# A change to a kernel

A Trainium2 kernel in Tile for eight cores. Each change is traced through the code before it is run; then its result is given, and at the end why.

## The inputs

From the reference program:

~~~python
D_MODEL = 1024
BATCH = 1
SEQ = 256
DEPTH = 2
GRID_W = 64
CTX_LEN = 256
NA_HEADS = 8
NA_HEAD_DIM = 64
NA_KH = 8
NA_KW = 16
NA_W = NA_HEADS * NA_HEAD_DIM
MLA_HEADS = 8
MLA_NOPE = 64
MLA_ROPE = 32
MLA_V = 64
MLA_Q_LORA = 256
MLA_KV_LORA = 128
MLA_OUT_W = MLA_HEADS * MLA_V
ROPE_THETA = 10000.0
Q_BLOCK = 128
MIX_W = NA_W + MLA_OUT_W
IN_COLS = 3 * NA_W + MLA_Q_LORA + MLA_KV_LORA + MLA_ROPE
SPLITS = [NA_W, 2 * NA_W, 3 * NA_W, 3 * NA_W + MLA_Q_LORA, 3 * NA_W + MLA_Q_LORA + MLA_KV_LORA]
POOL_WINDOWS = (2, 4, 8, 16)
POOL_GROUPS = len(POOL_WINDOWS)
POOL_GROUP = D_MODEL // POOL_GROUPS
FFN_DIM = 2816
N_EXPERTS = 8
TOP_K = 2
EXPERT_DIM = 3584
N_ATTN_LAYERS = (DEPTH + 1) // 2
N_POOL_LAYERS = DEPTH // 2
DEEPNORM_ALPHA = (2 * DEPTH) ** 0.25
DEEPNORM_BETA = (8 * DEPTH) ** -0.25
LN_EPS = 1e-5
RMS_EPS = 1e-6
kernel_name = 'hybrid_na_mla_pool_moe_trunk'
~~~

## The kernel

This version passes the check below. Parts that the changes do not touch are left out, as marked.

~~~python
import numpy as np
import ml_dtypes
import concourse.bass as bass
from concourse import mybir
F32 = mybir.dt.float32
BF = mybir.dt.bfloat16
I32 = mybir.dt.int32
U32 = mybir.dt.uint32
ACT = mybir.ActivationFunctionType
ALU = mybir.AluOpType
AX = mybir.AxisListType
ALL = ("core_a", "core_b", "hbm")
GROUPS = [list(range(8))]
ALPHA = 4 ** 0.25
# ... lines 15 to 30 left out
def _tables():
# ... lines 32 to 57 left out
    for q in range(256):
        qc = q % 64
        st = min(max(qc - 8, 0), 48)
        for k in range(256):
            if not (st <= k % 64 < st + 16):
                mask[q, k] = BIG
    mask = mask.reshape(2, 128, 256).transpose(1, 0, 2)
    cnt = np.zeros((8, 4, 32), np.float32)
    for g, w in enumerate((2, 4, 8, 16)):
        h = w // 2
        lo = np.clip(t - h, 0, 256)
        hi = np.clip(t + h, 0, 256)
        cnt[:, g, :] = (1.0 / (hi - lo)).reshape(8, 32)
    return tq, tk, fold, mask, cnt
def _norm_t(nc, i, ptiles, sums, pst, sb, ident, pT):
    p = ptiles[i]
    ri = sb([128, 1])
    nc.vector.reciprocal(ri[:], sums[i][:])
    nc.vector.tensor_scalar(out=p[:], in0=p[:], scalar1=ri[:], scalar2=None, op0=ALU.mult)
    ptp = pst([128, 4, 128], BF)
    for kt in range(4):
        nc.tensor.transpose(ptp[:, kt, :], p[:, 128 * kt:128 * kt + 128], ident[:])
    dst = pT[:, i // 2, :, 128 * (i % 2):128 * (i % 2) + 128]
    if i % 2:
        nc.scalar.copy(dst, ptp[:])
    else:
        nc.vector.tensor_copy(dst, ptp[:])
def kernel(tc, ins, outs):
# ... lines 86 to 89 left out
    ident_d = nc.inline_tensor(np.eye(128).astype(bf), name="ident")
    flip_d = nc.inline_tensor(np.ascontiguousarray(np.eye(128)[::-1]).astype(bf), name="flip")
    tq_d = nc.inline_tensor(tq_np, name="tq")
    tk_d = nc.inline_tensor(tk_np, name="tk")
    fold_d = nc.inline_tensor(fold_np, name="fold")
    mask_d = nc.inline_tensor(np.ascontiguousarray(mask_np).astype(bf), name="namask")
# ... lines 96 to 102 stand in the diff
        tc.sbuf_pool(name="const", bufs=1) as cp,
        tc.sbuf_pool(name="bw", bufs=1) as bp,
        tc.sbuf_pool(name="work", bufs=1) as kp,
        tc.sbuf_pool(name="moe", bufs=3) as ep,
        tc.tile_pool(name="ps", bufs=8, space=bass.MemoryType.PSUM) as ps,
        tc.manual_schedule(engines={mybir.EngineType.SP, mybir.EngineType.Activation, mybir.EngineType.DVE, mybir.EngineType.PE}),
    ):
        pid = nc.partition_id()
        uid = [0]
        early = tc.sbuf_pool(name="early", bufs=1)
        wp = early.__enter__()
        cur = [wp]
        def sb(shape, dt=F32, pool=None, name=None):
            uid[0] += 1
            return (pool or cur[0]).tile(shape, dt, name=name or f"t{uid[0]}")
# ... lines 118 to 129 stand in the diff
        nc.scalar.dma_start(out=cT[:, 0:1], in_=ins["c"].rearrange("a p -> p a"))
        nc.scalar.dma_start(out=cT[:, 1:2], in_=ins["c_ctx"][:].rearrange("(p a) -> p a", a=1))
        m0 = wp.tile([128, 2048], BF, name="m0")
# ... lines 133 to 137 left out
        ident = cp.tile([128, 128], BF, name="ident_s")
        ld(out=ident[:], in_=ident_d[:])
# ... lines 140 to 145 left out
        tkt = cp.tile([64, 64], F32, name="tkt")
        ld(out=tkt[:], in_=tk_d[bass.ds(pid, 1), :, :].rearrange("a p f -> p (a f)"))
        fold = cp.tile([64, 128], F32, name="fold_s")
# ... lines 149 to 157 left out
        def then(out_, in_):
            us = 2 * int(np.prod(out_.shape)) / 330e3
            steps.append((us, out_, in_))
        def release(us, after=None):
            if after is not None:
                jk = sb([1, 1], after.dtype, pool=kp)
                ld(out=jk[:], in_=after)
            while steps and us > 0:
                c, o_, i_ = steps.pop(0)
                ld(out=o_, in_=i_)
                us -= c
# ... lines 169 to 186 left out
        for t in range(2):
            for a_ in range(2):
                src = bass.AP(rb_, (6 - 2 * t + a_) * 31 - 48, [[1, 64], [31, 4], [1, 64]])
                then(nab[64 * a_:64 * a_ + 64, t, :].rearrange("p (a b) -> p a b", a=4), src)
        flip = cp.tile([128, 128], BF, name="flip_s")
# ... lines 192 to 206 left out
        cnt = cp.tile([128, 128], F32, name="cnt_s")
# ... lines 208 to 214 left out
        rw = bp.tile([128, 8, 8], BF, name="rw", offset=23552)
        then(rw[:], ins["moe_router"][0].rearrange("(k p) e -> p k e", p=128))
        tri = cp.tile([128, 128], BF, name="tri_s")
# ... lines 218 to 224 stand in the diff
        io512 = cp.tile([128, 512], F32, name="io512_s")
        then(io512[:], io512_d[:].to_broadcast([128, 512]))
        lnr = cp.tile([128, 2, 128], BF, name="lnr")
        for i, nm in enumerate(("ln2_g", "ln2_b")):
            then(lnr[:, i, :], ins[nm][1:2, bass.ds(pid * 128, 128)].to_broadcast([128, 128]))
        grow, brow = lnr[:, 0, :], lnr[:, 1, :]
        def load_expert(e):
            if e == 5:
                wgu = bp.tile([128, 2, 8, 448], BF, name="wgu5", offset=0)
                wd = bp.tile([128, 4, 1024], BF, name="wd5", offset=14336)
            else:
                pool_e = lp if e in (3, 4) else ep
# ... lines 237 to 243 stand in the diff
                    then(wgu[:, i, 4 * hf:4 * hf + 4, :], src[:, 4 * hf:4 * hf + 4, :])
            dsrc = ins["moe_w_down"][0, e]
            for t in range(3):
                then(wd[:, t, :], dsrc[128 * t:128 * t + 128, :])
            then(wd[64:128, 3, :], dsrc[384:448, :])
        for e in range(3):
            load_expert(e)
        ones = cp.tile([128, 128], BF, name="ones")
        nc.vector.memset(ones[:], 1.0)
        onesm = cp.tile([128, 3, 128], BF, name="onesm")
        for i, n in enumerate((1024, 256, 128)):
            nc.vector.memset(onesm[:, i, :], 1.0 / n)
        zer = cp.tile([128, 512], BF, name="zer")
        nc.gpsimd.memset(zer[:], 0.0)
        onesf = cp.tile([128, 8], F32, name="onesf")
        nc.vector.memset(onesf[:], 1.0)
        eps6 = cp.tile([128, 1], F32, name="eps6")
        nc.vector.memset(eps6[:], 1e-6)
        th = sb([128, 2])
        nc.scalar.activation(th[:], cT[:], ACT.Exp, scale=-1.0)
        nc.vector.tensor_scalar(out=th[:], in0=th[:], scalar1=1.0, scalar2=None, op0=ALU.add)
        nc.vector.reciprocal(th[:], th[:])
        sf = sb([128, 2])
        nc.vector.tensor_tensor(sf[:], th[:], cT[:], ALU.mult)
        s4 = sb([128, 4], BF)
        nc.vector.tensor_copy(s4[:, 0:2], sf[:])
        nc.vector.tensor_tensor(s4[:, 2:4], sf[:], s4[:, 0:2], ALU.subtract)
        pm = pst([128, 16, 4])
# ... lines 272 to 274 left out
        nc.scalar.copy(pmS[:], pm[:, :, 2:4])
# ... lines 276 to 279 left out
        release(6.5, after=e1[0:1, 0:1])
# ... lines 281 to 283 left out
        xo = kp.tile([128, 8, 64], BF, name="xo")
# ... lines 285 to 287 left out
        mb = sb([128, 96], pool=kp)
# ... lines 289 to 292 left out
        def lnp(i, l):
            return par[:, 16 * i + 8 * l:16 * i + 8 * l + 8]
# ... lines 295 to 304 left out
        def bc(v, n=32):
            return v.unsqueeze(2).to_broadcast([128, 8, n])
# ... lines 307 to 309 left out
        for s in range(2):
            sl = slice(32 * s, 32 * s + 32)
# ... lines 312 to 314 left out
        for s in range(2):
            sl = slice(32 * s, 32 * s + 32)
# ... lines 317 to 333 left out
        for m in range(2):
            nc.scalar.activation(sq[:, 32 * m:32 * m + 32], pq[m], ACT.Square)
        nc.scalar.activation(sq[:, 64:128], pkv, ACT.Square)
        pss = pst([128, 96])
# ... lines 338 to 342 left out
        nc.scalar.activation(rs[:], rs[:], ACT.Exp, scale=-0.5)
        trk = sb([64, 64])
        nc.vector.tensor_tensor(trk[:], pkr, tkt[:], ALU.mult)
        lat = sb([128, 192])
        pfold = pst([128, 64])
        mm(pfold[:], lhsT=fold[:], rhs=trk[:], start=True, stop=True)
        nc.scalar.copy(lat[:, 128:192], pfold[:])
        for m in range(2):
            nc.vector.scalar_tensor_tensor(lat[:, 32 * m:32 * m + 32], pq[m], gqk[:, m:m + 1], rs[:, 0:32], ALU.mult, ALU.mult)
        nc.vector.scalar_tensor_tensor(lat[:, 64:128], pkv, gqk[:, 2:3], rs[:, 32:96], ALU.mult, ALU.mult)
        e2 = sb([128, 384], BF)
        nc.vector.tensor_copy(e2[:, 0:192], lat[:])
        nc.vector.tensor_tensor(e2[:, 192:384], lat[:], e2[:, 0:192], ALU.subtract)
        xT = wp.tile([128, 8, 512], BF, name="xT")
        for t in range(4):
            px = pst([128, 8, 128], BF)
            for k in range(8):
                nc.tensor.transpose(px[:, k, :], xtok[:, t, 128 * k:128 * k + 128], ident[:])
            if t == 1:
                nc.scalar.copy(xT[:, :, 128 * t:128 * t + 128], px[:])
            else:
                nc.vector.tensor_copy(xT[:, :, 128 * t:128 * t + 128], px[:])
# ... lines 365 to 371 stand in the diff
                if k == 6:
                    nc.gpsimd.tensor_scalar(out=hT[:, k, sl], in0=xT[:, k, sl], scalar1=md[:, s, 8 + k:9 + k],
                                            scalar2=md[:, s, k:k + 1], op0=ALU.mult, op1=ALU.add)
                elif k % 4 == 3:
                    nc.scalar.activation(hT[:, k, sl], xT[:, k, sl], ACT.Identity,
                                         scale=md[:, s, 8 + k:9 + k], bias=md[:, s, k:k + 1])
                else:
                    nc.vector.tensor_scalar(out=hT[:, k, sl], in0=xT[:, k, sl], scalar1=md[:, s, 8 + k:9 + k],
                                            scalar2=md[:, s, k:k + 1], op0=ALU.mult, op1=ALU.add)
# ... lines 381 to 384 left out
        pqa = pst([64, 256])
        for k in range(8):
            mm(pqa[:], lhsT=wna[:, k, 0, :], rhs=hT[:, k, 256:512], start=(k == 0), stop=(k == 7))
        pka = pst([64, 512])
# ... lines 389 to 394 left out
        pqm = pst([128, 256])
# ... lines 396 to 401 left out
        pkn = pst([64, 512])
# ... lines 403 to 425 left out
        for t in range(2):
            sl = slice(128 * t, 128 * t + 128)
# ... lines 428 to 454 left out
        def s_trans(i, eng):
# ... lines 456 to 458 left out
            dst = pT[:, i // 2, :, 128 * (i % 2):128 * (i % 2) + 128]
            if eng == "act":
                nc.scalar.copy(dst, ptp[:])
            else:
                nc.vector.tensor_copy(dst, ptp[:])
        def s_pv(h):
            v = (va, vb)[h]
            sl = slice(64 * h, 64 * h + 64)
            for kt in range(4):
                mm(po[sl, :], lhsT=v[:, kt, :], rhs=pT[:, h, kt, :], start=(kt == 0), stop=(kt == 3))
# ... lines 469 to 472 left out
        nc.scalar.copy(va[:], pva[:])
# ... lines 474 to 479 left out
        nc.scalar.copy(vb[:], pvb[:])
# ... lines 481 to 488 left out
        prS = sb([128, 80])
        nc.scalar.copy(prS[:], pr[:, :, 2])
        e1b = sb([128, 80])
# ... lines 492 to 497 stand in the diff
        s_pv(1)
        nc.vector.tensor_copy(oT[64:128, :], po[64:128, :])
        mv = sb([128, 80], pool=kp)
        def modv(l, ch):
            o = ch * 8 - 16 if l == 0 else 32 + ch * 8
# ... lines 503 to 518 stand in the diff
                for h in range(2):
                    inc += cc.remote_dma_broadcast_einops(yr_[h][:], ya[h][:].rearrange("p d f t -> p d (f t)"), remote_sem=r,
                                                          rearrange="R P S F -> S P R F")
# ... lines 522 to 546 stand in the diff
            st = sb([128, 32], name="ln_st")
# ... lines 548 to 574 stand in the diff
        mid = tc.sbuf_pool(name="mid", bufs=1, reuse_waits="tile")
# ... lines 576 to 584 stand in the diff
        gps = sb([128, 8], pool=kp)
# ... lines 586 to 597 stand in the diff
        for c in range(3):
            rows = 128 if c < 2 else 96
            pgu = pst([128, 2, 256])
            for i, w in enumerate((fg, fu)):
                for k in range(8):
                    mm(pgu[0:rows, i, :].rearrange("p (r t) -> p r t", r=8), lhsT=w[:, k, 128 * c:128 * c + rows], rhs=hv[:, k, :, :],
                       start=(k == 0), stop=(k == 7))
            t = sb([128, 256], BF, name="glu_t")
            nc.scalar.activation(t[0:rows, :], pgu[0:rows, 0, :], ACT.Silu)
            nc.vector.tensor_tensor(hid[0:rows, c, :], t[0:rows, :], pgu[0:rows, 1, :], ALU.mult)
        nc.scalar.preload_act_table_set("natural_log_exp_and_others")
        yps = ytiles()
        for f in range(8):
# ... lines 611 to 627 stand in the diff
        nc.scalar.copy(hx[:, :, 40:48], hal4[:, bass.ds(pid + 2, 1), :, 0:8].rearrange("p a f t -> p (a f) t"))
        sw = [sb([128, 8, 48]) for _ in range(4)]
        nc.vector.tensor_tensor(sw[0][:, :, 0:47], hx[:, :, 0:47], hx[:, :, 1:48], ALU.add)
        nc.vector.tensor_tensor(sw[1][:, 2:8, 0:45], sw[0][:, 2:8, 0:45], sw[0][:, 2:8, 2:47], ALU.add)
        nc.vector.tensor_tensor(sw[2][:, 4:8, 0:41], sw[1][:, 4:8, 0:41], sw[1][:, 4:8, 4:45], ALU.add)
        nc.vector.tensor_tensor(sw[3][:, 6:8, 0:33], sw[2][:, 6:8, 0:33], sw[2][:, 6:8, 8:41], ALU.add)
        av = sb([128, 8, 32])
        for g, st in enumerate((7, 6, 4, 0)):
            ci = cnt[:, 32 * g:32 * g + 32].unsqueeze(1).to_broadcast([128, 2, 32])
            nc.vector.tensor_tensor(av[:, 2 * g:2 * g + 2, :], sw[g][:, 2 * g:2 * g + 2, st:st + 32], ci, ALU.mult)
        mix = sb([128, 8, 32], BF)
        nc.vector.tensor_tensor(mix[:], av[:], hx[:, :, 8:40], ALU.subtract)
        py = pst([128, 8, 32])
        for g in range(4):
            for o in range(2):
# ... lines 643 to 649 stand in the diff
        nc.vector.tensor_tensor(h2l[:], h2[:], h2h[:], ALU.subtract)
        mid.__exit__(None, None, None)
        mt = tc.sbuf_pool(name="mt", bufs=1, reuse_waits="tile")
        mp = mt.__enter__()
        cur[0] = mp
        plT = pst([8, 64])
        for k in range(8):
            for i, hh in enumerate((h2h, h2l)):
                mm(plT[:, 32 * i:32 * i + 32], lhsT=rw[:, k, :], rhs=hh[:, k, :], start=(k == 0 and i == 0), stop=(k == 7),
                   skip_group_check=True)
        lT = sb([8, 2, 16, 2])
        nc.vector.tensor_copy(lT[:].rearrange("e i p j -> e (i p j)"), plT[:])
        h2s = sb([16, 2, 1024], BF)
        pht = [pst([16, 1024], BF) for _ in range(2)]
        plg = pst([16, 2, 8])
# ... lines 665 to 719 stand in the diff
        mm(prk[:, 0:8], lhsT=tri[:], rhs=msk[:, 0:8], start=True, stop=True)
        mm(prk[:, 8:16], lhsT=tri[:], rhs=msk[:, 8:16], start=True, stop=False)
        mm(prk[:, 8:16], lhsT=ones[:], rhs=msk[:, 0:8], start=False, stop=True)
        cnti = sb([1, 8], I32)
        nc.vector.tensor_scalar(out=cnti[:], in0=prk[0:1, 16:24], scalar1=48.0, scalar2=None, op0=ALU.max)
        rks = sb([128, 16])
        nc.vector.tensor_tensor(rks[:], prk[:, 0:16], msk[:], ALU.mult)
        ysl = mp.tile([128, 8, 768], BF, name="ysl", bufs=1)
        hse = [mp.tile([128, 8, 256], BF, name=f"hse{b}", bufs=1) for b in range(2)]
        hid2 = [mp.tile([128, 4, 256], BF, name=f"hid2{b}", bufs=1) for b in range(2)]
# ... lines 730 to 739 stand in the diff
        off = sb([128, 9])
        nc.vector.memset(off[:, 0:1], 0.0)
        nc.vector.tensor_tensor_scan(off[:, 1:9], onesf[:, 0:8], nb[:], 0.0, ALU.mult, ALU.add)
        offi = sb([1, 8], I32)
        nc.vector.tensor_copy(offi[:], off[0:1, 0:8])
        pos = sb([128, 2, 8])
        nc.vector.tensor_tensor(pos[:], prk[:, 0:16].rearrange("p (j e) -> p j e", j=2),
                                off[:, 0:8].unsqueeze(1).to_broadcast([128, 2, 8]), ALU.add)
        nc.gpsimd.tensor_tensor(pos[:], pos[:], msk[:].rearrange("p (j e) -> p j e", j=2), ALU.mult)
        yps.append(pst([128, 2, 256]))
        ET = mybir.EngineType
# ... lines 751 to 763 stand in the diff
            for b in bs:
                for f in range(2):
                    for j in range(2):
                        mm(pgu[b][:, f, :].shape_from_register(spe), lhsT=h2t[:, j, 256 * b + 128 * f:256 * b + 128 * f + 128],
                           rhs=st[:, j, :].shape_from_register(spe), start=(j == 0), stop=(j == 1))
                nc.scalar.activation(hse[e % 2][:, 2 * b:2 * b + 2, :].shape_from_register(sac), pgu[b][:].shape_from_register(sac), ACT.Copy)
        def gate_up(e, spe):
            for c in range(4):
                lo, c0 = (0, 128 * c) if c < 3 else (64, 320)
                for i in range(2):
                    for k in range(8):
# ... lines 775 to 782 stand in the diff
                    mm(yps[f // 2][:, f % 2, :].shape_from_register(spe), lhsT=wts[e][1][:, c, 128 * f:128 * f + 128],
                       rhs=hid2[e % 2][:, c, :].shape_from_register(spe), start=(c == 0 and f % 2 == 0), stop=(c == 3), skip_group_check=True)
        def y_out(e):
            if e == 0:
                o_d = o_a = 0
            else:
                o_d = rload(offi[0:1, e:e + 1], ET.DVE, 0, 512)
                o_a = rload(offi[0:1, e:e + 1], ET.Activation, 0, 512)
# ... lines 791 to 796 stand in the diff
            for q in range(2):
                for r in range(8):
# ... lines 799 to 804 stand in the diff
        for e in range(8):
            if e + 1 < 8:
                select(e + 1)
            gate_up(e, sp[e][0])
            if e == 7:
                nc.scalar.preload_act_table_set("natural_log_exp_and_others")
            if e + 1 < 8:
                sp[e + 1] = counts(e + 1)
                gather_e(e + 1, *sp[e + 1], range(3))
            down(e, sp[e][0], 0)
# ... lines 815 to 843 stand in the diff
            for j in range(2):
                nc.tensor.transpose(pG[:, q, 128 * j:128 * j + 128], gsl[:, j, 128 * q:128 * q + 128], ident[:])
# ... lines 846 to 870 stand in the diff
        nc.vector.tensor_reduce(tot[:], ssr[:].rearrange("p r f -> p f r"), AX.X, ALU.add)
        nc.vector.tensor_scalar(out=tot[:], in0=tot[:], scalar1=1.0 / 1024.0, scalar2=None, op0=ALU.mult)
        msq = sb([128, 2])
        nc.vector.tensor_tensor(msq[:], tot[:, 0:2], tot[:, 0:2], ALU.mult)
        rstd = sb([128, 2])
        nc.vector.scalar_tensor_tensor(rstd[:], tot[:, 2:4], 1e-5, msq[:], ALU.add, ALU.subtract)
        nc.scalar.activation(rstd[:], rstd[:], ACT.Ln)
        nc.scalar.activation(rstd[:], rstd[:], ACT.Exp, scale=-0.5)
        xf = sb([128, 2, 128], BF)
        for j in range(2):
            nc.vector.scalar_tensor_tensor(rt[:, j, :], rt[:, j, :], tot[:, j:j + 1], grow[:], ALU.subtract, ALU.mult)
        for j in range(2):
            nc.vector.scalar_tensor_tensor(xf[:, j, :], rt[:, j, :], rstd[:, j:j + 1], brow[:], ALU.mult, ALU.add)
        xr = mp.tile([128, 2, 8, 128], BF, name="xr", bufs=1)
        gather(xf[:], "R p j f -> S p j R f", xr[:])
        nc.sync.dma_start(out=out[0].rearrange("(p j) f -> p j f", j=2), in_=xr[:].rearrange("p j r f -> p j (r f)"))
        mt.__exit__(None, None, None)
        late.__exit__(None, None, None)
~~~

## The check

Each version is built for the chip and then run in the instruction-level simulator with its race detector on. The run must end, and the outputs must be finite and agree with the reference within bounds. A version can fail by a data race, a semaphore race, a deadlock, NaN or inf, wrong values, a read of memory that it has not written, or a refusal by the build. The simulator fills memory that was never written with NaN and refuses most reads of bytes that still belong to an earlier tile. Tile gives a tile its slot at its first write; tiles of one tag take their slots in the order in which the code first writes them, while other ready work may be reordered; a deadlock over slots is found when the kernel is built. The race detector takes semaphore waits and drains, with what follows from them, as order. Queue order serves between TensorE's matmuls and transposes, except in the row-tile case below; on another engine it does not order a compute instruction's write after an earlier compute instruction's read, whatever the distance. It also counts as data races, when nothing orders them, two engines on one PSUM bank and 32-partition quadrant, reads included; two matmuls from different row tiles of one tiling mode into one bank and quadrant; and two Pool instructions in which different Q7 cores both read or both write the same 16 partitions, the cores being counted from each operand's start partition. A wait on an engine's compute instruction covers its earlier compute instructions. Most reads of SBUF or PSUM bytes last written under another tensor's name are refused, padding included.

## Change 1, to the kernel above

~~~diff
--- before.py
+++ after.py
@@ -96,7 +96,7 @@
     cnt_d = nc.inline_tensor(np.ascontiguousarray(np.broadcast_to(cnt_np.reshape(8, 1, 128), (8, 128, 128))), name="cnt")
     tri_d = nc.inline_tensor(np.triu(np.ones((128, 128))).astype(bf), name="tri")
     id8_d = nc.inline_tensor(np.eye(8, dtype=np.float32), name="id8")
-    io8_d = nc.inline_tensor(np.tile(np.arange(8, dtype=np.float32), (16, 1)), name="io8")
+    io8_d = nc.inline_tensor(np.tile(np.arange(8, dtype=np.float32), (128, 1)), name="io8")
     io256_d = nc.inline_tensor(np.arange(1, 257).astype(bf).reshape(1, 256), name="io256")
     io512_d = nc.inline_tensor(np.arange(1, 513, dtype=np.float32).reshape(1, 512), name="io512")
     with (
@@ -118,12 +118,19 @@
         def pst(shape, dt=F32):
             return ps.tile(shape, dt, name="g")
         mm = nc.tensor.matmul
-        def gather(send, pat, recv, alltoall=False):
+        def gather(send, pat, recv, alltoall=False, mid=None):
             with tc.collective(replica_groups=GROUPS, shared_outs=[recv], sems=1) as cc:
                 (r,) = cc.sems
                 kw = {"rearrange": pat} if alltoall else {"repeat": pat}
                 inc = cc.remote_dma_broadcast_einops(recv, send, remote_sem=r, **kw)
+                if mid is not None:
+                    mid()
                 cc.wait_inc(r, inc, acquire=[recv])
+        def warm(n):
+            if n:
+                wt = pst([128, 512])
+                for _ in range(n):
+                    mm(wt[:], lhsT=ones[:], rhs=zer[:], start=True, stop=True)
         ld = nc.sync.dma_start
         nc.scalar.preload_act_table_set("natural_log_exp_and_others")
         cT = sb([128, 2], BF)
@@ -218,7 +225,7 @@
         then(tri[:], tri_d[:])
         id8 = cp.tile([8, 8], F32, name="id8_s")
         then(id8[:], id8_d[:])
-        io8 = cp.tile([16, 8], F32, name="io8_s")
+        io8 = cp.tile([128, 8], F32, name="io8_s")
         then(io8[:], io8_d[:])
         io256 = cp.tile([128, 256], BF, name="io256_s")
         then(io256[:], io256_d[:].to_broadcast([128, 256]))
@@ -237,7 +244,7 @@
                 wgu = pool_e.tile([128, 2, 8, 448], BF, name="wgu")
                 wd = pool_e.tile([128, 4, 1024], BF, name="wd")
             wts[e] = (wgu, wd)
-            nc.gpsimd.memset(wd[0:64, 3, :], 0.0)
+            nc.vector.memset(wd[0:64, 3, :], 0.0)
             for i, nm in enumerate(("moe_w_gate", "moe_w_up")):
                 src = ins[nm][0, e].rearrange("(k p) c -> p k c", p=128)
                 for hf in range(2):
@@ -365,7 +372,7 @@
         hT = wp.tile([128, 8, 512], BF, name="hT")
         lg = sb([128, 8, 384], BF)
         gather(e2[:], "R p f -> S p R f", lg[:])
-        release(18.0, after=e2[0:1, 383:384])
+        release(11.5, after=e2[0:1, 383:384])
         for s in range(2):
             for k in range(8):
                 sl = slice(256 * (1 - s), 256 * (1 - s) + 256)
@@ -492,6 +499,7 @@
         nc.vector.tensor_tensor(e1b[:], pr[:, :, 0], prS[:], ALU.add)
         e1br = sb([128, 8, 80], pool=kp)
         gather(e1b[:], "R p f -> S p R f", e1br[:])
+        release(4.0, after=e1b[0:1, 0:1])
         s_pv(0)
         s_trans(3, "act")
         nc.vector.tensor_copy(oT[0:64, :], po[0:64, :])
@@ -503,16 +511,17 @@
             return mv[:, o:o + 8]
         def ytiles():
             return [pst([128, 2, 256]) for _ in range(4)]
-        def rs_send(yps, us):
+        def rs_send(yps, us, gv):
             ya = [cur[0].tile([128, 8, 4, 32], BF, name=f"ysend{h}") for h in range(2)]
             yr_ = [cur[0].tile([128, 8, 128], BF, name=f"yrecv{h}") for h in range(2)]
             for b in range(4):
                 src = yps[b][:].rearrange("p f (d t) -> p d f t", d=8)
                 dst = ya[b // 2][:, :, 2 * (b % 2):2 * (b % 2) + 2, :]
                 if b % 2:
-                    nc.scalar.copy(dst, src)
+                    for f in range(2):
+                        nc.scalar.activation(dst[:, :, f, :], src[:, :, f, :], ACT.Copy, scale=gv[:, 2 * b + f:2 * b + f + 1])
                 else:
-                    nc.vector.tensor_copy(dst, src)
+                    nc.vector.tensor_tensor(dst, src, gv[:, 2 * b:2 * b + 2].unsqueeze(1).unsqueeze(3).to_broadcast([128, 8, 2, 32]), ALU.mult)
             with tc.collective(replica_groups=GROUPS, shared_outs=[yr_[0][:], yr_[1][:]], sems=1) as cc:
                 (r,) = cc.sems
                 inc = 0
@@ -522,25 +531,30 @@
                 cc.wait_inc(r, inc, acquire=[yr_[0][:], yr_[1][:]])
             release(us, after=ya[1][0:1, 0, 0, 0:1])
             return yr_
-        def rs_sum(yr_):
-            py = pst([128, 8, 32])
+        def rs_sum(yr_, xa):
+            ps_ = [pst([128, 4, 32]) for _ in range(2)]
+            for h in range(2):
+                for i in range(2):
+                    mm(ps_[h][:], lhsT=ident[:], rhs=xa[:, 4 * h:4 * h + 4, i, :], start=(i == 0), stop=False)
+            warm(4)
             for h in range(2):
                 for r in range(8):
-                    mm(py[:, 4 * h:4 * h + 4, :].rearrange("p f t -> p (f t)"), lhsT=ident[:], rhs=yr_[h][:, r, :], start=(r == 0), stop=(r == 7))
-            return py
+                    mm(ps_[h][:].rearrange("p f t -> p (f t)"), lhsT=ident[:], rhs=yr_[h][:, r, :], start=False, stop=(r == 7))
+            return ps_
         def fuse(gain, beta, sc, sh):
             gb = sb([128, 2, 8], pool=kp)
             nc.gpsimd.tensor_tensor(gb[:, 0, :], gain, sc, ALU.mult)
             nc.gpsimd.tensor_tensor(gb[:, 1, :], beta, sc, ALU.mult)
             nc.gpsimd.tensor_tensor(gb[:, 1, :], gb[:, 1, :], sh, ALU.add)
             return gb
-        def layernorm(xa, py, gv, gain, beta, gb, dst):
-            r = sb([128, 8, 32], name="ln_r")
-            nc.vector.tensor_tensor(r[:], py[:], bc(gv), ALU.mult)
-            nc.vector.tensor_tensor(r[:], r[:], xa, ALU.add)
+        def layernorm(rp, gain, beta, gb, dst, keep):
             r2 = sb([128, 8, 2, 32], BF, name="ln_r2")
-            nc.scalar.activation(r2[:, :, 1, :], r[:], ACT.Square)
-            nc.vector.tensor_copy(r2[:, :, 0, :], r[:])
+            for h in range(2):
+                sl = slice(4 * h, 4 * h + 4)
+                nc.scalar.activation(r2[:, sl, 1, :], rp[h], ACT.Square)
+            for h in range(2):
+                sl = slice(4 * h, 4 * h + 4)
+                nc.vector.tensor_copy(r2[:, sl, 0, :], rp[h])
             pstat = pst([128, 2, 32])
             for k in range(8):
                 mm(pstat[:], lhsT=onesm[:, 0, :], rhs=r2[:, k, :, :], start=(k == 0), stop=(k == 7))
@@ -548,27 +562,40 @@
             nc.scalar.activation(st[:], pstat[:, 0, :], ACT.Square)
             var = sb([128, 32], name="ln_var")
             nc.vector.scalar_tensor_tensor(var[:], pstat[:, 1, :], 1e-5, st[:], ALU.add, ALU.subtract)
+            mean = sb([128, 32], name="ln_mean")
+            nc.vector.tensor_copy(mean[:], pstat[:, 0, :])
             nc.scalar.activation(var[:], var[:], ACT.Ln)
             nc.scalar.activation(var[:], var[:], ACT.Exp, scale=-0.5)
-            mean = pstat[:, 0, :].unsqueeze(1).to_broadcast([128, 8, 32])
             rstd = var[:].unsqueeze(1).to_broadcast([128, 8, 32])
+            r = sb([128, 8, 32], name="ln_r")
             rg = sb([128, 8, 32], name="ln_rg")
-            nc.vector.tensor_tensor(r[:], r[:], mean, ALU.subtract)
+            for h in range(2):
+                sl = slice(4 * h, 4 * h + 4)
+                nc.vector.tensor_tensor(r[:, sl, :], rp[h], mean[:].unsqueeze(1).to_broadcast([128, 4, 32]), ALU.subtract)
             nc.vector.tensor_tensor(rg[:], r[:], bc(gb[:, 0, :]), ALU.mult)
             nc.vector.tensor_tensor(rg[:], rg[:], rstd, ALU.mult)
             nc.vector.tensor_tensor(dst, rg[:], bc(gb[:, 1, :]), ALU.add)
             xn = sb([128, 8, 32], pool=kp)
+            xb = sb([128, 8, 2, 32], BF, pool=kp) if keep else None
             def rest():
-                nc.gpsimd.tensor_tensor(xn[:], r[:], rstd, ALU.mult)
+                tc.keep_in_program_order(nc.gpsimd.tensor_tensor(xn[:], r[:], rstd, ALU.mult))
                 nc.gpsimd.tensor_tensor(xn[:], xn[:], bc(gain), ALU.mult)
                 nc.gpsimd.tensor_tensor(xn[:], xn[:], bc(beta), ALU.add)
                 nc.gpsimd.tensor_scalar(out=xn[:], in0=xn[:], scalar1=ALPHA, scalar2=None, op0=ALU.mult)
-            return xn, rest
+                if keep:
+                    nc.gpsimd.tensor_copy(xb[:, :, 0, :], xn[:])
+                    nc.gpsimd.tensor_tensor(xb[:, :, 1, :], xn[:], xb[:, :, 0, :], ALU.subtract)
+            return xn, xb, rest
         yps = ytiles()
         for f in range(8):
             mm(yps[f // 2][:, f % 2, :], lhsT=wo[:, 128 * f:128 * f + 128], rhs=oT[:], start=True, stop=True)
-        xa0 = sb([128, 8, 32], pool=kp)
-        nc.gpsimd.tensor_scalar(out=xa0[:], in0=xo[:, :, 0:32], scalar1=ALPHA, scalar2=None, op0=ALU.mult)
+        nc.vector.tensor_reduce(mv[:], e1br[:].rearrange("p r f -> p f r"), AX.X, ALU.add)
+        nc.vector.tensor_tensor(mv[:], mv[:], mb[:, 16:96], ALU.add)
+        xa0 = sb([128, 8, 2, 32], BF, pool=kp)
+        xa0f = sb([128, 8, 32])
+        nc.gpsimd.tensor_scalar(out=xa0f[:], in0=xo[:, :, 0:32], scalar1=ALPHA, scalar2=None, op0=ALU.mult)
+        nc.gpsimd.tensor_copy(xa0[:, :, 0, :], xa0f[:])
+        nc.gpsimd.tensor_tensor(xa0[:, :, 1, :], xa0f[:], xa0[:, :, 0, :], ALU.subtract)
         early.__exit__(None, None, None)
         late = tc.sbuf_pool(name="late", bufs=2, reuse_waits="tile")
         lp = late.__enter__()
@@ -576,9 +603,7 @@
         cur[0] = mid.__enter__()
         for e in (3, 4, 5):
             load_expert(e)
-        yr0 = rs_send(yps, 6.0)
-        nc.vector.tensor_reduce(mv[:], e1br[:].rearrange("p r f -> p f r"), AX.X, ALU.add)
-        nc.vector.tensor_tensor(mv[:], mv[:], mb[:, 16:96], ALU.add)
+        yr0 = rs_send(yps, 6.0, modv(0, 2))
         gb0 = fuse(lnp(0, 0), lnp(1, 0), modv(0, 4), modv(0, 3))
         gb1 = fuse(lnp(2, 0), lnp(3, 0), modv(1, 1), modv(1, 0))
         gb2 = fuse(lnp(0, 1), lnp(1, 1), modv(1, 4), modv(1, 3))
@@ -586,12 +611,18 @@
         nc.gpsimd.tensor_tensor(gps[:], modv(1, 2), par[:, 64:72], ALU.mult)
         g2o = kp.tile([128, 1], F32, name="g2o")
         nc.gpsimd.tensor_copy(g2o[:], modv(1, 5)[:, bass.ds(pid, 1)])
+        g2d = kp.tile([128, 2, 128], BF, name="g2d")
+        g2f = sb([128, 128])
+        nc.gpsimd.tensor_scalar(out=g2f[:], in0=ident[:], scalar1=g2o[:], scalar2=None, op0=ALU.mult)
+        nc.gpsimd.tensor_copy(g2d[:, 0, :], g2f[:])
+        nc.gpsimd.tensor_tensor(g2d[:, 1, :], g2f[:], g2d[:, 0, :], ALU.subtract)
+        g2row = kp.tile([128, 128], F32, name="g2row")
         h1 = sb([128, 8, 32], BF)
-        xa1, rest1 = layernorm(xa0[:], rs_sum(yr0), modv(0, 2), lnp(0, 0), lnp(1, 0), gb0, h1[:])
+        xa1, xb1, rest1 = layernorm([t_[:] for t_ in rs_sum(yr0, xa0)], lnp(0, 0), lnp(1, 0), gb0, h1[:], True)
         nc.scalar.preload_act_table_set("silu_and_others")
         h1g = sb([128, 8, 256], BF)
-        gather(h1[:].rearrange("p f t -> p (f t)"), "R p f -> S p R f", h1g[:])
-        rest1()
+        gather(h1[:].rearrange("p f t -> p (f t)"), "R p f -> S p R f", h1g[:], mid=rest1)
+        warm(8)
         release(12.0, after=h1[0:1, 0, 0:1])
         hv = h1g[:].rearrange("p r (f t) -> p f r t", f=8)
         hid = sb([128, 3, 256], BF)
@@ -611,17 +642,20 @@
             for c in range(3):
                 rows = 128 if c < 2 else 96
                 mm(yps[f // 2][:, f % 2, :], lhsT=fd[0:rows, c, 128 * f:128 * f + 128], rhs=hid[0:rows, c, :], start=(c == 0), stop=(c == 2))
-        yr1 = rs_send(yps, 6.5)
+        yr1 = rs_send(yps, 6.5, modv(0, 5))
+        pg2 = pst([128, 128])
+        for i in range(2):
+            mm(pg2[:], lhsT=ones[:], rhs=g2d[:, i, :], start=(i == 0), stop=(i == 1))
+        nc.vector.tensor_copy(g2row[:], pg2[:])
         hx = sb([128, 8, 48])
-        xa2, rest2 = layernorm(xa1[:], rs_sum(yr1), modv(0, 5), lnp(2, 0), lnp(3, 0), gb1, hx[:, :, 8:40])
+        xa2, _, rest2 = layernorm([t_[:] for t_ in rs_sum(yr1, xb1)], lnp(2, 0), lnp(3, 0), gb1, hx[:, :, 8:40], False)
         e6 = sb([128, 8, 16], BF)
         nc.scalar.copy(e6[:, :, 0:8], hx[:, :, 8:16])
         nc.vector.tensor_copy(e6[:, :, 8:16], hx[:, :, 32:40])
         hal = sb([128, 10, 128], BF)
         nc.vector.memset(hal[:, 0, :], 0.0)
         nc.vector.memset(hal[:, 9, :], 0.0)
-        gather(e6[:].rearrange("p f t -> p (f t)"), "R p f -> S p R f", hal[:, 1:9, :])
-        rest2()
+        gather(e6[:].rearrange("p f t -> p (f t)"), "R p f -> S p R f", hal[:, 1:9, :], mid=rest2)
         release(11.0, after=e6[0:1, 0, 0:1])
         hal4 = hal[:].rearrange("p s (f t) -> p s f t", f=8)
         nc.vector.tensor_copy(hx[:, :, 0:8], hal4[:, bass.ds(pid, 1), :, 8:16].rearrange("p a f t -> p (a f) t"))
@@ -643,7 +677,10 @@
                 for k in range(2):
                     mm(py[:, 2 * g + o, :], lhsT=pw[:, g, k, 128 * o:128 * o + 128], rhs=mix[:, 2 * g + k, :], start=(k == 0), stop=(k == 1))
         h2 = sb([128, 8, 32])
-        ax2, rest3 = layernorm(xa2[:], py, gps[:], lnp(0, 1), lnp(1, 1), gb2, h2[:])
+        rp2 = sb([128, 8, 32])
+        nc.vector.tensor_tensor(rp2[:], py[:], bc(gps[:]), ALU.mult)
+        nc.vector.tensor_tensor(rp2[:], rp2[:], xa2[:], ALU.add)
+        ax2, ax2b, rest3 = layernorm([rp2[:, 0:4, :], rp2[:, 4:8, :]], lnp(0, 1), lnp(1, 1), gb2, h2[:], True)
         h2h = sb([128, 8, 32], BF, pool=kp)
         nc.scalar.copy(h2h[:], h2[:])
         h2l = sb([128, 8, 32], BF, pool=kp)
@@ -665,55 +702,55 @@
         for j in range(2):
             for i in range(2):
                 mm(plg[:, j, :], lhsT=lT[:, i, :, j], rhs=id8[:], start=(i == 0), stop=(i == 1))
+        nc.scalar.preload_act_table_set("silu_and_others")
         for j in range(2):
             for k in range(8):
                 nc.tensor.transpose(pht[j][:, 128 * k:128 * k + 128], h2h[:, k, j::2], ident[:])
         nc.scalar.copy(h2s[:, 0, :], pht[0][:])
         lg2 = sb([16, 2, 8])
         nc.vector.tensor_copy(lg2[:], plg[:])
-        top = sb([16, 2, 8])
-        tix = sb([16, 2, 8], U32)
-        for j in range(2):
-            nc.vector.max(top[:, j, :], lg2[:, j, :])
-        for j in range(2):
-            nc.vector.max_index(tix[:, j, :], top[:, j, :], lg2[:, j, :])
-        w12 = sb([16, 2, 2])
-        nc.vector.tensor_tensor(w12[:, :, 1:2], top[:, :, 1:2], top[:, :, 0:1], ALU.subtract)
-        nc.scalar.activation(w12[:, :, 1:2], w12[:, :, 1:2], ACT.Exp)
-        nc.scalar.copy(h2s[:, 1, :], pht[1][:])
-        tif = sb([16, 2, 2])
+        nc.vector.tensor_copy(h2s[:, 1, :], pht[1][:])
+        h2t = mp.tile([128, 2, 1024], BF, name="h2t", bufs=1)
+        lgl = mp.tile([128, 2, 8], F32, name="lgl", bufs=1)
+        ax2r = mp.tile([128, 8, 2, 32], BF, name="ax2r", bufs=1)
+        with tc.collective(replica_groups=GROUPS, shared_outs=[h2t[:], lgl[:], ax2r[:]], sems=3) as cc:
+            r0, r1, r2 = cc.sems
+            i1 = cc.remote_dma_broadcast_einops(lgl[:], lg2[:], remote_sem=r1, repeat="R p j e -> S (R p) j e")
+            i0 = cc.remote_dma_broadcast_einops(h2t[:], h2s[:], remote_sem=r0, repeat="R p j f -> S (R p) j f")
+            rest3()
+            cc.wait_inc(r1, i1, acquire=[lgl[:]])
+            cc.wait_inc(r0, i0, acquire=[h2t[:]])
+            i2 = cc.remote_dma_broadcast_einops(ax2r[:], ax2b[:].rearrange("p f i t -> p f (i t)"), remote_sem=r2,
+                                                rearrange="R p S t -> S p R t", strict_dest=False)
+            cc.wait_inc(r2, i2, acquire=[ax2r[:]])
+        release(100, after=h2s[0:1, 0, 0:1])
+        top = sb([128, 2, 8])
+        tix = sb([128, 2, 8], U32)
+        for j in range(2):
+            nc.vector.max(top[:, j, :], lgl[:, j, :])
+        for j in range(2):
+            nc.vector.max_index(tix[:, j, :], top[:, j, :], lgl[:, j, :])
+        tif = sb([128, 2, 2])
         nc.vector.tensor_copy(tif[:], tix[:, :, 0:2])
-        eq = sb([16, 2, 2, 8])
+        eq = sb([128, 2, 2, 8])
         for i in range(2):
-            nc.vector.tensor_tensor(eq[:, i, :, :], io8[:].unsqueeze(1).to_broadcast([16, 2, 8]),
-                                    tif[:, :, i:i + 1].to_broadcast([16, 2, 8]), ALU.is_equal)
-        nc.vector.tensor_scalar(out=w12[:, :, 0:1], in0=w12[:, :, 1:2], scalar1=1.0, scalar2=None, op0=ALU.add)
-        nc.vector.reciprocal(w12[:, :, 0:1], w12[:, :, 0:1])
-        nc.vector.tensor_tensor(w12[:, :, 1:2], w12[:, :, 1:2], w12[:, :, 0:1], ALU.mult)
-        nc.scalar.preload_act_table_set("silu_and_others")
-        gts = sb([16, 2, 8])
-        for i in range(2):
-            nc.vector.tensor_tensor(eq[:, i, :, :], eq[:, i, :, :], w12[:, :, i:i + 1].to_broadcast([16, 2, 8]), ALU.mult)
-        nc.vector.tensor_tensor(gts[:], eq[:, 0, :, :], eq[:, 1, :, :], ALU.add)
-        h2t = mp.tile([128, 2, 1024], BF, name="h2t", bufs=1)
-        gal = mp.tile([128, 2, 8], F32, name="gal", bufs=1)
-        ax2r = mp.tile([128, 8, 32], F32, name="ax2r", bufs=1)
-        with tc.collective(replica_groups=GROUPS, shared_outs=[h2t[:], gal[:], ax2r[:]], sems=3) as cc:
-            r0, r1, r2 = cc.sems
-            i0 = cc.remote_dma_broadcast_einops(h2t[:], h2s[:], remote_sem=r0, repeat="R p j f -> S (R p) j f")
-            i1 = cc.remote_dma_broadcast_einops(gal[:], gts[:], remote_sem=r1, repeat="R p j e -> S (R p) j e")
-            cc.wait_inc(r0, i0, acquire=[h2t[:]])
-            cc.wait_inc(r1, i1, acquire=[gal[:]])
-            rest3()
-            i2 = cc.remote_dma_broadcast_einops(ax2r[:], ax2[:], remote_sem=r2, rearrange="R p S t -> S p R t")
-            cc.wait_inc(r2, i2, acquire=[ax2r[:]])
-        release(100, after=gts[0:1, 0, 0:1])
+            nc.vector.tensor_tensor(eq[:, i, :, :], io8[:].unsqueeze(1).to_broadcast([128, 2, 8]),
+                                    tif[:, :, i:i + 1].to_broadcast([128, 2, 8]), ALU.is_equal)
+        msk = sb([128, 16], BF)
+        nc.vector.tensor_tensor(msk[:].rearrange("p (j e) -> p j e", j=2), eq[:, 0, :, :], eq[:, 1, :, :], ALU.add)
+        gal = sb([128, 2, 8])
+        w12 = sb([128, 2, 2])
+        def gate_weights():
+            nc.vector.tensor_tensor(w12[:, :, 1:2], top[:, :, 1:2], top[:, :, 0:1], ALU.subtract)
+            nc.scalar.activation(w12[:, :, 1:2], w12[:, :, 1:2], ACT.Sigmoid)
+            nc.vector.tensor_scalar(out=w12[:, :, 0:1], in0=w12[:, :, 1:2], scalar1=-1.0, scalar2=1.0, op0=ALU.mult, op1=ALU.add)
+            for i in range(2):
+                nc.vector.tensor_tensor(eq[:, i, :, :], eq[:, i, :, :], w12[:, :, i:i + 1].to_broadcast([128, 2, 8]), ALU.mult)
+            nc.vector.tensor_tensor(gal[:], eq[:, 0, :, :], eq[:, 1, :, :], ALU.add)
         pgu = [pst([128, 2, 256]) for _ in range(4)]
         yps = [pst([128, 2, 256]) for _ in range(3)]
         for t_ in pgu + yps:
             mm(t_[:].rearrange("p a b -> p (a b)"), lhsT=ones[:], rhs=zer[:], start=True, stop=True)
-        msk = sb([128, 16], BF)
-        nc.vector.tensor_scalar(out=msk[:], in0=gal[:].rearrange("p j e -> p (j e)"), scalar1=0.0, scalar2=None, op0=ALU.is_gt)
         prk = pst([128, 24])
         mm(prk[:, 16:24], lhsT=ones[:], rhs=msk[:, 0:8], start=True, stop=False)
         mm(prk[:, 16:24], lhsT=ones[:], rhs=msk[:, 8:16], start=False, stop=True)
@@ -730,10 +767,12 @@
         sil = [mp.tile([128, 256], BF, name=f"sil{b}", bufs=1) for b in range(2)]
         for b in range(2):
             nc.gpsimd.memset(hid2[b][0:64, 3, :], 0.0)
+            nc.gpsimd.memset(sil[b][:], 0.0)
         sel = [mp.tile([128, 2, 256], BF, name=f"sel{b}", bufs=1) for b in range(2)]
         def select(e):
+            eng = nc.vector if e < 2 else nc.gpsimd
             for j in range(2):
-                nc.vector.tensor_scalar(out=sel[e % 2][:, j, :], in0=io256[:], scalar1=rks[:, 8 * j + e:8 * j + e + 1], scalar2=None, op0=ALU.is_equal)
+                eng.tensor_scalar(out=sel[e % 2][:, j, :], in0=io256[:], scalar1=rks[:, 8 * j + e:8 * j + e + 1], scalar2=None, op0=ALU.is_equal)
         select(0)
         nb = sb([128, 8])
         nc.vector.tensor_copy(nb[:], prk[:, 16:24])
@@ -751,13 +790,16 @@
         why = "counts of 256 tokens"
         def rload(ap, eng, lo, hi):
             return nc.values_load(ap, engines=[eng], min_val=lo, max_val=hi, skip_runtime_bounds_check_because=why)
+        sil_sh = {}
         def counts(e):
             n_pe = rload(cnti[0:1, e:e + 1], ET.PE, 48, 256)
             n_act = rload(cnti[0:1, e:e + 1], ET.Activation, 48, 256)
             spe = nc.tensor.shape_register(e)
             nc.tensor.move_shape([spe], [[(1, n_pe)]])
             sac = nc.scalar.shape_register(e)
-            nc.scalar.move_shape([sac], [[(1, n_act), (256, 2)]])
+            ssl = nc.scalar.shape_register(8 + e)
+            nc.scalar.move_shape([sac, ssl], [[(1, n_act), (256, 2)], [(1, n_act)]])
+            sil_sh[e] = ssl
             return spe, sac
         def gather_e(e, spe, sac, bs):
             st = sel[e % 2]
@@ -775,8 +817,18 @@
                         mm(pgu[c][:, i, :].shape_from_register(spe), lhsT=wts[e][0][:, i, k, c0:c0 + 128],
                            rhs=hse[e % 2][:, k, :].shape_from_register(spe), start=(k == 0), stop=(k == 7))
                 s = sil[c % 2]
-                nc.scalar.activation(s[lo:128, :], pgu[c][lo:128, 0, :], ACT.Silu)
+                nc.scalar.activation(s[lo:128, :].shape_from_register(sil_sh[e]), pgu[c][lo:128, 0, :].shape_from_register(sil_sh[e]), ACT.Silu)
                 nc.vector.tensor_tensor(hid2[e % 2][lo:128, c, :], s[lo:128, :], pgu[c][lo:128, 1, :], ALU.mult)
+                if c == 0 and e:
+                    y_out(e - 1)
+                    if e < 3:
+                        load_expert(e + 5)
+                        release(100)
+                    if e == 7:
+                        send_half(0)
+                if c == 0 and not e:
+                    gate_weights()
+                    combine_matrix()
         def down(e, spe, part):
             for f in range(8):
                 for c in ((0, 1, 2), (3,))[part]:
@@ -791,6 +843,23 @@
             for b in range(2):
                 nc.vector.tensor_copy(ysl[:, 2 * b:2 * b + 2, bass.ds(o_d, 256)], yps[b][:])
                 nc.scalar.copy(ysl[:, 4 + 2 * b:6 + 2 * b, bass.ds(o_a, 256)], yps[2 + b][:])
+        gsl = mp.tile([128, 2, 512], BF, name="gsl", bufs=1)
+        def combine_matrix():
+            pr2 = sb([128, 2, 4])
+            nc.vector.tensor_reduce(pr2[:, :, 0:1], pos[:], AX.X, ALU.max)
+            nc.vector.tensor_reduce(pr2[:, :, 1:2], pos[:], AX.X, ALU.add)
+            nc.vector.tensor_tensor(pr2[:, :, 1:2], pr2[:, :, 1:2], pr2[:, :, 0:1], ALU.subtract)
+            gq = sb([128, 2, 8])
+            nc.vector.tensor_tensor(gq[:], pos[:], pr2[:, :, 0:1].to_broadcast([128, 2, 8]), ALU.is_equal)
+            nc.vector.tensor_tensor(gq[:], gq[:], gal[:], ALU.mult)
+            nc.vector.tensor_reduce(pr2[:, :, 2:3], gq[:], AX.X, ALU.add)
+            nc.vector.tensor_reduce(pr2[:, :, 3:4], gal[:], AX.X, ALU.add)
+            nc.vector.tensor_tensor(pr2[:, :, 3:4], pr2[:, :, 3:4], pr2[:, :, 2:3], ALU.subtract)
+            gs2 = mp.tile([128, 2, 512], BF, name="gs2", bufs=1)
+            for j in range(2):
+                nc.gpsimd.tensor_scalar(out=gsl[:, j, :], in0=io512[:], scalar1=pr2[:, j, 0:1], scalar2=pr2[:, j, 2:3], op0=ALU.is_equal, op1=ALU.mult)
+                nc.gpsimd.tensor_scalar(out=gs2[:, j, :], in0=io512[:], scalar1=pr2[:, j, 1:2], scalar2=pr2[:, j, 3:4], op0=ALU.is_equal, op1=ALU.mult)
+                nc.gpsimd.tensor_tensor(gsl[:, j, :], gsl[:, j, :], gs2[:, j, :], ALU.add)
         ysm = [None, None]
         def sum_half(h):
             ysm[h] = pst([128, 2, 128])
@@ -799,6 +868,11 @@
                     mm(ysm[h][:, q, :], lhsT=hse[h][:, r, 128 * q:128 * q + 128], rhs=ident[:], start=(r == 0), stop=(r == 7))
         def send_half(h):
             gather(ysl[:, :, 256 * h:256 * h + 256], "R p S x -> S p R x", hse[h][:], alltoall=True)
+        ax2t = mp.tile([128, 2, 2, 128], BF, name="ax2t", bufs=1)
+        for i in range(2):
+            for j in range(2):
+                nc.gpsimd.tensor_copy(ax2t[:, i, j, :].rearrange("p (r q) -> p r q", r=8),
+                                      ax2r[:, :, i, :].rearrange("p r (q j) -> p r j q", j=2)[:, :, j, :])
         sp = {0: counts(0)}
         gather_e(0, *sp[0], range(4))
         mm(yps[3][:].rearrange("p a b -> p (a b)"), lhsT=ones[:], rhs=zer[:], start=True, stop=True)
@@ -815,29 +889,7 @@
             if e + 1 < 8:
                 gather_e(e + 1, *sp[e + 1], (3,))
             down(e, sp[e][0], 1)
-            y_out(e)
-            if e == 6:
-                send_half(0)
-            if e == 0:
-                pr2 = sb([128, 2, 4])
-                nc.vector.tensor_reduce(pr2[:, :, 0:1], pos[:], AX.X, ALU.max)
-                nc.vector.tensor_reduce(pr2[:, :, 1:2], pos[:], AX.X, ALU.add)
-                nc.vector.tensor_tensor(pr2[:, :, 1:2], pr2[:, :, 1:2], pr2[:, :, 0:1], ALU.subtract)
-                gq = sb([128, 2, 8])
-                nc.vector.tensor_tensor(gq[:], pos[:], pr2[:, :, 0:1].to_broadcast([128, 2, 8]), ALU.is_equal)
-                nc.vector.tensor_tensor(gq[:], gq[:], gal[:], ALU.mult)
-                nc.vector.tensor_reduce(pr2[:, :, 2:3], gq[:], AX.X, ALU.add)
-                nc.vector.tensor_reduce(pr2[:, :, 3:4], gal[:], AX.X, ALU.add)
-                nc.vector.tensor_tensor(pr2[:, :, 3:4], pr2[:, :, 3:4], pr2[:, :, 2:3], ALU.subtract)
-                gsl = mp.tile([128, 2, 512], BF, name="gsl", bufs=1)
-                gs2 = mp.tile([128, 2, 512], BF, name="gs2", bufs=1)
-                for j in range(2):
-                    nc.gpsimd.tensor_scalar(out=gsl[:, j, :], in0=io512[:], scalar1=pr2[:, j, 0:1], scalar2=pr2[:, j, 2:3], op0=ALU.is_equal, op1=ALU.mult)
-                    nc.gpsimd.tensor_scalar(out=gs2[:, j, :], in0=io512[:], scalar1=pr2[:, j, 1:2], scalar2=pr2[:, j, 3:4], op0=ALU.is_equal, op1=ALU.mult)
-                    nc.gpsimd.tensor_tensor(gsl[:, j, :], gsl[:, j, :], gs2[:, j, :], ALU.add)
-            if e < 2:
-                load_expert(e + 6)
-                release(100)
+        y_out(7)
         send_half(1)
         pG = pst([128, 4, 256], BF)
         for q in range(4):
@@ -846,25 +898,29 @@
         gm = mp.tile([128, 4, 256], BF, name="gm", bufs=1)
         nc.vector.tensor_copy(gm[:], pG[:])
         yT = mp.tile([128, 4, 128], BF, name="yT", bufs=1)
+        g2r = g2row[:].unsqueeze(1).to_broadcast([128, 2, 128])
+        prt = [pst([128, 128]) for _ in range(2)]
+        for j in range(2):
+            for i in range(2):
+                mm(prt[j][:], lhsT=ax2t[:, i, j, :], rhs=ident[:], start=(i == 0), stop=False)
         sum_half(0)
-        nc.vector.tensor_copy(yT[:, 0:2, :], ysm[0][:])
+        nc.vector.tensor_tensor(yT[:, 0:2, :], ysm[0][:], g2r, ALU.mult)
+        for j in range(2):
+            for q in range(2):
+                mm(prt[j][:], lhsT=gm[:, q, 128 * j:128 * j + 128], rhs=yT[:, q, :], start=False, stop=False)
+        warm(2)
         sum_half(1)
-        nc.scalar.copy(yT[:, 2:4, :], ysm[1][:])
-        pyf = pst([128, 2, 8, 16])
-        for st in range(4):
-            mm(pyf[:].rearrange("p j r q -> p (j r q)"), lhsT=yT[:, st, :], rhs=gm[:, st, :], start=(st == 0), stop=(st == 3))
-        rb = sb([128, 2, 8, 16], BF)
-        nc.vector.scalar_tensor_tensor(rb[:], pyf[:], g2o[:], ax2r[:].rearrange("p r (q j) -> p j r q", j=2), ALU.mult, ALU.add)
-        prt = pst([128, 2, 128], BF)
-        for j in range(2):
-            nc.tensor.transpose(prt[:, j, :], rb[:, j, :, :].rearrange("p r q -> p (r q)"), ident[:])
+        nc.vector.tensor_tensor(yT[:, 2:4, :], ysm[1][:], g2r, ALU.mult)
+        for j in range(2):
+            for q in range(2, 4):
+                mm(prt[j][:], lhsT=gm[:, q, 128 * j:128 * j + 128], rhs=yT[:, q, :], start=False, stop=(q == 3))
         rt = sb([128, 2, 128])
-        nc.vector.tensor_copy(rt[:], prt[:])
         sst = sb([128, 4])
         sjk = sb([128, 2, 128])
         for j in range(2):
+            nc.vector.tensor_scalar(out=rt[:, j, :], in0=prt[j][:], scalar1=1.0, scalar2=0.0, op0=ALU.mult, op1=ALU.add, accum_out=sst[:, j:j + 1])
+        for j in range(2):
             nc.scalar.activation(sjk[:, j, :], rt[:, j, :], ACT.Square, accum_out=sst[:, 2 + j:3 + j])
-        nc.vector.tensor_reduce(sst[:, 0:2], rt[:], AX.X, ALU.add)
         ssr = sb([128, 8, 4])
         gather(sst[:], "R p f -> S p R f", ssr[:])
         tot = sb([128, 4])
~~~

### Trace

1. Hunks, in order.
- `io8_d`/`io8`: 16 rows become 128.
- `gather` gains `mid`; `warm(n)` writes one PSUM tile of tag "g".
- `load_expert`: the memset of `wd[0:64, 3, :]` moves from `nc.gpsimd` to `nc.vector`.
- `release(18.0…)` becomes 11.5, and `release(4.0…)` follows the `e1br` gather.
- `rs_send` applies the gate `gv`; `rs_sum` adds the residual by identity matmuls into two PSUM tiles; `layernorm` takes halves `rp` and may write `xb`.
- `mv` is computed earlier; `xa0` becomes a BF high/low pair; `g2d`, `g2row`, `pg2` are new.
- Routing: raw logits are broadcast into `lgl`, top-2 runs on 128 partitions, `ax2r` becomes a BF pair with `strict_dest=False`.
- Experts: `select` on Pool for e >= 2, SiLU through a shape register, `y_out(e-1)`, loads and `send_half(0)` moved into `gate_up`.
- Tail: the final sum is accumulated in `prt[j]`.

2. `io8`: source [128, 8], tile [128, 8], read as `to_broadcast([128, 2, 8])`. The load is in `steps`, and `release(100, after=h2s…)` stands before the `eq` lines. Sound.

3. The memset move is taken in order of calls. Experts 0, 1, 2 take fresh slots of `ep` (bufs=3), so those memsets wait on nothing. Expert 6 is loaded in `gate_up(1)` after `y_out(0)` and reuses expert 0's slot; `down(0, …, 1)` was issued on PE earlier. Expert 7 in `gate_up(2)` reuses expert 1's slot likewise. Experts 3 and 4 sit in `late`, over `early`; their earlier readers already stand above in the code.

4. Expert 5 differs: `wd5` is `bp.tile([128, 4, 1024], BF, name="wd5", offset=14336)`, bytes 14336 to 14336+8192=22528, and `wgu5` is 2·8·448·2=14336 bytes at offset 0. What else lives in `bp`? Most allocations there are left out; printed is `rw` at `offset=23552`. The sizes of the middle-phase weights follow from their uses: `fg` and `fu` [128, 8, 352] are 5632 bytes each (2816/8=352, rows 128+128+96), `fd` [128, 3, 1024] is 6144, `pw` [128, 4, 2, 256] is 4096, `wo` [128, 1024] is 2048. The sum is 5632+5632+6144+4096+2048=23552, exactly where `rw` starts. This is an inference, since the lines are unseen, but the fit is to the byte. In any packing of those five, an 8192-byte window overlaps more than `wo`.

5. When are those weights last read? `fg`, `fu` in the `pgu` loop, `fd` in the second `yps` loop, `pw` in `py[:, 2 * g + o, :]`. All stand after `for e in (3, 4, 5): load_expert(e)`. So the first write of `wd5` must be held until those reads have ended. That first write is now `nc.vector.memset(wd[0:64, 3, :], 0.0)`.

6. Can DVE go past it? `tc.manual_schedule(engines={… DVE, PE})` names DVE, which is then kept in code order; Pool is not in the set. The new `tc.keep_in_program_order(nc.gpsimd…)` agrees that Pool may otherwise be reordered. Formerly the Pool memset could be placed late. Next on DVE after it comes `rs_send(yps, 6.0, modv(0, 2))` with `nc.vector.tensor_tensor(dst, src, gv…)`. That line feeds the first reduce-scatter, then `rs_sum`, `layernorm`, `h1`, and only then the PE reads of `fg`, `fd` and `pw`. The memset waits for those reads, and the reads wait for DVE work behind the memset: a cycle. No printed line gives `wd5` separate bytes.

7. Could the SP loads of expert 5 show the same cycle before the change? `then(...)` only queues them; they follow experts 0 to 4 (each about 8 µs by `2*prod/330e3`), and the releases before `release(100…)` total about 40 to 60 on paper. So they are issued late, after `pw` is used. Only the memset is emitted at call time. This supports the reading that expert 5 is meant for after the pool phase.

8. Earlier release total: 6.5+11.5+4 against 6.5+18 before the first `rs_send`. The lines that queue the first loads are left out, so which tensors fall in the missing 2.5 is undecided.

9. `rs_sum`: each `ps_[h]` is its own bank, opens with `start=(i == 0)`, and later matmuls have `start=False`. `warm(4)` uses a third tile, so its start clears another bank. `ones` and `zer` are set early. The Trainium skill's PSUM page says `first_mm` clears bits only in the written bank and quadrants, so the open sums survive. Scaling in `rs_send` reads one PSUM input and one SBUF input, which is legal on DVE; `mv` is written before it now.

10. `layernorm`: `mean` is copied to SBUF, so each DVE subtract has one PSUM input `rp[h]`. `rest1` writes `xb` before `rs_sum(yr1, xb1)` reads it. The `keep=False` call returns None, unused.

11. Routing: w2=sigmoid(l2−l1), w1=1−w2, equal to the old weights. `msk` is taken from `eq` before `gate_weights` scales it. `ax2b` viewed as [128, 8, 64] gives 64 elements per peer, and the four-dimensional `ax2r` holds 8·64; what `strict_dest=False` permits is not printed.

12. Experts: `sil` is zeroed, so columns past the count stay finite; `down` reads only the `spe` columns. `y_out(e-1)` precedes `down(e)` in PE order. In `gate_up(7)`, `send_half(0)` sends columns 0 to 255; expert 7's offset is 512 minus at most 256, so it writes none of them, and `hse[0]` was last read by `gate_up(6)`.

13. PSUM slots: `pgu` 4, `yps` 3, `prk` 1 make eight; `yps[3]` is first written after the `prk` readers. The tail needs `pG`, two `prt`, two `ysm` and one warm tile, six. Tokens lie on partitions and features along the free axis for `prt`, `yT·g2row` and `ax2t` alike, so the values agree.

14. Weighing: one serious fault stands, the DVE memset of `wd5` over weights read later, with DVE held in code order. It rests on the inferred `bp` layout. Slots are settled at the build, so it would be met before any value or race. The other uncertain places, the release amounts and `strict_dest`, weigh less. The forecast is a deadlock found over the slot of `wd5`.

Verdict before the run: it deadlocks (chance of passing: 27 in 100).

### Result

The version deadlocked.

~~~text
concourse.bass_interp.DeadlockException: Deadlock detected!
Tile wd5_766 (needed by I-767, InstMemset from kernel.py::247) is waiting for a slot of tag 'offset=14336 bytes=8192 bufs=1 align_bytes=32' of pool 'bw' (bufs=1); live tiles on the bytes of that tag's free slots: fd_164, pw_165.
If tiles on the same bytes must be live at the same time, give one of them other bytes, for example with offset= or a larger ring window.
Core 0, ins I-772, InstTensorTensor from kernel.py::524 deadlocked waiting for instruction I-767, InstMemset from kernel.py::247 to start in instruction I-772
Core 0, ins I-775, InstTensorTensor from kernel.py::524 deadlocked waiting for instruction I-772, InstTensorTensor from kernel.py::524 to start in instruction I-775
Core 0, ins I-780, InstRemoteDMABroadcastHostgenTriggerAnt from kernel.py::529 deadlocked waiting for instruction I-772, InstTensorTensor from kernel.py::524 to complete in instruction I-780
Core 0, ins I-781, InstRemoteDMABroadcastHostgenTriggerAnt from kernel.py::529 deadlocked waiting for instruction I-775, InstTensorTensor from kernel.py::524 to complete in instruction I-781
Core 0, ins I-781, InstRemoteDMABroadcastHostgenTriggerAnt from kernel.py::529 deadlocked waiting for instruction I-780, InstRemoteDMABroadcastHostgenTriggerAnt from kernel.py::529 to start in instruction I-781
Core 0, ins I-782, InstRemoteWaitInc from kernel.py::531 deadlocked waiting for instruction I-780, InstRemoteDMABroadcastHostgenTriggerAnt from kernel.py::529 to complete in instruction I-782
Core 0, ins I-782, InstRemoteWaitInc from kernel.py::531 deadlocked waiting for instruction I-781, InstRemoteDMABroadcastHostgenTriggerAnt from kernel.py::529 to complete in instruction I-782
Core 0, ins I-784, InstDMACopy from kernel.py::171 deadlocked waiting for instruction I-775, InstTensorTensor from kernel.py::524 to complete in instruction I-784
[cut]
~~~

## Trying a fix

Steps 4 to 6 found this: I-767, the wd5_766 memset, waits on live fd_164 and pw_165; I-772, the line-524 gate multiply, waits behind it. The cut message adds sends I-780 and I-781. Expert 5 must be allocated and cleared after pw's last matmul, keeping DVE.

~~~diff
--- before.py
+++ after.py
@@ -602,5 +602,5 @@
         mid = tc.sbuf_pool(name="mid", bufs=1, reuse_waits="tile")
         cur[0] = mid.__enter__()
-        for e in (3, 4, 5):
+        for e in (3, 4):
             load_expert(e)
         yr0 = rs_send(yps, 6.0, modv(0, 2))
@@ -724,4 +724,5 @@
                                                 rearrange="R p S t -> S p R t", strict_dest=False)
             cc.wait_inc(r2, i2, acquire=[ax2r[:]])
+        load_expert(5)
         release(100, after=h2s[0:1, 0, 0:1])
         top = sb([128, 2, 8])
~~~

The wd5 memset now follows the fd and pw matmuls on every path, so its wait no longer feeds them. Experts 3 and 4 stay queued first and 6 and 7 come later, so queue order is kept, and the full release still issues expert 5 before its use. No space is added. The remaining risk is a fault hidden by the build deadlock, such as strict_dest, the shape registers or PSUM slots in the tail. Chance of passing: 66 in 100.

The patched version deadlocked.

~~~text
concourse.bass_interp.DeadlockException: Deadlock detected!
Core 0, ins I-1184, BassTilePoolBoundary (release boundary of pool mid) from kernel.py::688 deadlocked waiting for instruction I-1243, InstTensorTensor from kernel.py::581 to complete in instruction I-1184
Core 0, ins I-1184, BassTilePoolBoundary (release boundary of pool mid) from kernel.py::688 deadlocked waiting for instruction I-2921, BassTileRelease from test.py::544 to start in instruction I-1184
Core 0, ins I-1184, BassTilePoolBoundary (release boundary of pool mid) from kernel.py::688 deadlocked waiting for instruction I-2919, BassTileRelease from test.py::544 to start in instruction I-1184
Core 0, ins I-1185, BassTilePoolBoundary (alloc boundary of pool mt) from kernel.py::690 deadlocked waiting for instruction I-1184, BassTilePoolBoundary (release boundary of pool mid) from kernel.py::688 to start in instruction I-1185
[cut]
~~~

### A second try, on top of the first

The first fault is gone: no wd5 tile is named, and one it hid now shows. I-1184, the release boundary of mid at line 688, waits for I-1243 and for the tile releases I-2921 and I-2919. I-1243, line 581, is the first multiply of the last rest: it reads r and, through rstd, var, both allocated in mid. Yet rest3() is called in the routing collective, after mid.__exit__. Before the change a Pool multiply could move ahead of the boundary; the new tc.keep_in_program_order likely holds it behind, while I-1185, mt's alloc boundary, waits for I-1184. The rest is cut. The repair must put the last reads of r and var before the exit. Calling rest3() there needs no space; moving both tiles to kp would. rest1 and rest2 already run inside mid.

~~~diff
--- before.py
+++ after.py
@@ -686,4 +686,5 @@
         h2l = sb([128, 8, 32], BF, pool=kp)
         nc.vector.tensor_tensor(h2l[:], h2[:], h2h[:], ALU.subtract)
+        rest3()
         mid.__exit__(None, None, None)
         mt = tc.sbuf_pool(name="mt", bufs=1, reuse_waits="tile")
@@ -718,5 +719,4 @@
             i1 = cc.remote_dma_broadcast_einops(lgl[:], lg2[:], remote_sem=r1, repeat="R p j e -> S (R p) j e")
             i0 = cc.remote_dma_broadcast_einops(h2t[:], h2s[:], remote_sem=r0, repeat="R p j f -> S (R p) j f")
-            rest3()
             cc.wait_inc(r1, i1, acquire=[lgl[:]])
             cc.wait_inc(r0, i0, acquire=[h2t[:]])
~~~

The ordered multiply now stands before the boundary and needs only r and var, which DVE and Activation finish without anything from mt, so the cycle is open. xn and xb lie in kp, so ax2b survives for the third broadcast, and no byte is added. Values stay the same. What remains is a fault behind this second deadlock: strict_dest, the new shape registers, the accumulation across ident matmuls or the PSUM slots of the tail. Chance of passing: 66 in 100.

The patched version passed the check.

The pass confirms that both cycles are open; it does not prove either half of the last patch alone, and the patched version was not run on a chip. The patch cures the fault; it gives up `rest3` running inside the routing collective. Two words are too strong: in the first cause, "must be allocated" (a slot comes at the first write, so only the memset needed moving), and in the second, "must put", since `kp` tiles outlive `mid`.

## Why change 1 failed

Two rules decide the case. Tile gives a tile its slot at its first write, and an engine named in `tc.manual_schedule` keeps code order, so nothing behind that write on the engine may be needed by the readers it waits for. Before the change the memset stood on Pool, outside the set.

A pool's release boundary waits for every use of its tiles. Where a later pool takes its bytes, as `mt` does here, a use written after the exit works only while it may be moved ahead of that pool's uses. `tc.keep_in_program_order` took that freedom from the first multiply of `rest3`; how it orders the multiply against the boundary is read from its name and from the second message.

On a chip. The build stops while the instructions are being ordered, so no program exists and nothing reaches a chip.

The trace in hindsight. The forecast of the failing run was right, by the right cause. Steps 4 to 6 decided it; step 4's layout of `bw` rested on left-out lines, and the message confirms `fd` and `pw` as live tiles under `wd5`.

A second deadlock lay behind the first. Step 6 quotes `tc.keep_in_program_order`, but no step follows it to `rest3()`, which reads `r` and `var` after `mid` has been closed. Step 10 looks at `rest1` and stops there.

False, step 13: tokens do not lie on partitions in `prt`, `yT` and `ax2t` alike. Only `prt` is laid out so. `ax2t` has features on partitions and tokens along the free axis, and the matmul with `ident` turns it; `yT` has expert slots on partitions, and `gm` maps those to tokens. The sums still line up in `prt`, and the count of six tiles is right.

False, step 12: "in PE order". `y_out` holds only DVE and ScalarE instructions; it stands before `down(e)` in the order of the code.

False, step 10: "each DVE subtract has one PSUM input". In the third call of `layernorm` both halves are slices of `rp2`, an SBUF tile, so that call's subtracts have none. The line stays legal.

Step 8's release amounts and step 11's `strict_dest=False` were open in the failing run; the patched version keeps both and passes.

To carry over. When a memset that gives a tile its slot moves from a freely ordered engine to one held in code order, check that every reader of the tiles now on those bytes can finish without later work on that engine. When an instruction is newly held in program order, check that it stands before the exit of every pool whose tiles it reads or writes.
